# A change to a kernel

A Trainium2 kernel in Tile. Each change is traced through the code before it is run; then its result is given, and at the end why.

## The inputs

From the reference program:

~~~python
D_MODEL = 2048
BATCH = 1
SEQ = 256
DEPTH = 2
N_MIXERS = 2
GLA_HEADS = 4
GLA_DK = D_MODEL // 2
GLA_DV = D_MODEL
GLA_DK_HEAD = GLA_DK // GLA_HEADS
GLA_DV_HEAD = GLA_DV // GLA_HEADS
GLA_RANK = 16
GLA_TAU = 16.0
GLA_CHUNK = 64
FOX_HEADS = 16
FOX_HEAD_DIM = D_MODEL // FOX_HEADS
FOX_Q_BLOCK = 128
D_FF = 5632
CONV_WIDTH = 3
NORM_EPS = 1e-6
MOD_SCALE = 0.1
kernel_name = "hybrid_gla_fox_convffn_adaln"
_drawn_inputs = setup_inputs
def setup_inputs(seed: int = 0) -> dict:
    key = jax.random.key(seed)
    ks = jax.random.split(key, 24)
    n_gla = (DEPTH + 1) // 2
    n_fox = DEPTH // 2
    f32 = jnp.float32
    def w(k, shape, fan_in, scale=1.0):
        return (scale * fan_in ** -0.5) * jax.random.normal(k, shape, f32)
    def gain(k, shape):
        return 1.0 + 0.05 * jax.random.normal(k, shape, f32)
    gla_in = 2 * GLA_DK + 2 * GLA_DV + GLA_RANK
    fox_in = 4 * D_MODEL + FOX_HEADS
    return {
        "x": jax.random.normal(ks[0], (BATCH, SEQ, D_MODEL), f32),
        "c": jax.random.normal(ks[1], (BATCH, D_MODEL), f32),
        "w_mod": w(ks[2], (DEPTH, D_MODEL, 6 * D_MODEL), D_MODEL, MOD_SCALE),
        "b_mod": 0.02 * jax.random.normal(ks[3], (DEPTH, 6 * D_MODEL), f32),
        "norm_mix": gain(ks[4], (DEPTH, D_MODEL)),
        "norm_ffn": gain(ks[5], (DEPTH, D_MODEL)),
        "gla_w_in": w(ks[6], (n_gla, D_MODEL, gla_in), D_MODEL),
        "gla_w_gate": w(ks[7], (n_gla, GLA_RANK, GLA_DK), GLA_RANK),
        "gla_b_gate": 0.1 * jax.random.normal(ks[8], (n_gla, GLA_DK), f32),
        "gla_norm": gain(ks[9], (n_gla, GLA_DV)),
        "gla_w_out": w(ks[10], (n_gla, GLA_DV, D_MODEL), GLA_DV),
        "fox_w_in": w(ks[11], (n_fox, D_MODEL, fox_in), D_MODEL),
        "fox_b_f": 3.0 + 0.5 * jax.random.normal(ks[12], (n_fox, FOX_HEADS), f32),
        "fox_q_norm": gain(ks[13], (n_fox, FOX_HEAD_DIM)),
        "fox_k_norm": gain(ks[14], (n_fox, FOX_HEAD_DIM)),
        "fox_w_out": w(ks[15], (n_fox, D_MODEL, D_MODEL), D_MODEL),
        "ffn_w_up": w(ks[16], (DEPTH, D_MODEL, 2 * D_FF), D_MODEL),
        "ffn_conv_w": w(ks[17], (DEPTH, CONV_WIDTH, 2 * D_FF), CONV_WIDTH),
        "ffn_conv_b": 0.02 * jax.random.normal(ks[18], (DEPTH, 2 * D_FF), f32),
        "ffn_w_down": w(ks[19], (DEPTH, D_FF, D_MODEL), D_FF),
        "norm_final": gain(ks[20], (D_MODEL,)),
    }
def setup_inputs(seed=0):
    import zlib
    import numpy as np
    out = dict(_drawn_inputs(seed))
    spreads = {}
    factors = {'fox_q_norm': 8.0, 'fox_k_norm': 8.0, 'ffn_conv_b': 3.043}
    for name, (base, spread) in spreads.items():
        noise = np.random.default_rng([zlib.crc32(name.encode()), seed]).standard_normal(out[name].shape)
        drawn = base * np.exp(spread * noise) if base else spread * noise
        out[name] = __import__('jax').numpy.asarray(drawn.astype(out[name].dtype))
    for name, factor in factors.items():
        out[name] = (out[name] * factor).astype(out[name].dtype)
    return out
~~~

## The kernel

This version passes the check below. Parts that the changes do not touch are left out, as marked.

~~~python
from collections import deque
from contextlib import ExitStack
import concourse.bass as bass
import concourse.tile as tile
from concourse import mybir
from concourse.masks import make_identity
from concourse._compat import with_exitstack
F32 = mybir.dt.float32
F32R = mybir.dt.float32r
BF16 = mybir.dt.bfloat16
I32 = mybir.dt.int32
AF = mybir.ActivationFunctionType
# ... lines 13 to 15 left out
P = 128
D = 2048
T = 256
TT = T // P
KT = D // P
# ... lines 21 to 23 left out
RANK = 16
CH = 64
GH = 4
FH = 16
SECT = {"sh_m": 0, "sc_m": 1, "g_m": 2, "sh_f": 3, "sc_f": 4, "g_f": 5}
RING = 8
LOOK = 6
AHEAD = 3
WIDE = 4
SLOAD = 100
STAGE = 3
# ... lines 35 to 38 left out
HEAD = 4
# ... lines 40 to 50 left out
PS = (6, 2)
GP0 = 0.9
GP1 = 1.2
NTS = 4
DEFER = True
N5 = 5
MARKS = (4, 9, 16)
# ... lines 58 to 70 stand in the diff
def kernel_body(
    ctx: ExitStack,
    tc: tile.TileContext,
    x, c, w_mod, b_mod, norm_mix, norm_ffn,
    gla_w_in, gla_w_gate, gla_b_gate, gla_norm, gla_w_out,
    fox_w_in, fox_b_f, fox_q_norm, fox_k_norm, fox_w_out,
    ffn_w_up, ffn_conv_w, ffn_conv_b, ffn_w_down, norm_final,
    out,
):
    nc = tc.nc
    const = ctx.enter_context(tc.tile_pool(name="const", bufs=1))
    ring = ctx.enter_context(tc.tile_pool(name="ring", bufs=RING))
    big = ctx.enter_context(tc.tile_pool(name="big", bufs=NBIG))
    accp = ctx.enter_context(tc.tile_pool(name="accp", bufs=2))
    split = ctx.enter_context(tc.tile_pool(name="split", bufs=AHEAD + 1))
    tmp = ctx.enter_context(tc.tile_pool(name="tmp", bufs=2))
    psA = ctx.enter_context(tc.tile_pool(name="psA", bufs=PS[0], space=PSUM))
    psM = ctx.enter_context(tc.tile_pool(name="psM", bufs=PS[1], space=PSUM)) if PS[1] else psA
    cnt = [0]
    order = {"v": None, "f": None, "w": None}
    def nm(s):
        cnt[0] += 1
        return f"{s}_{cnt[0]}"
    def bigt(shape, s="big"):
        return big.tile(shape, F32, tag="s8", name=nm(s))
    def ringt(shape, s="w"):
        return ring.tile(shape, F32, tag="w", name=nm(s))
    def t2(s="t2"):
        return tmp.tile([P, 512], F32, tag="t2", bufs=T2, name=nm(s))
    def t23(s="t2"):
# ... lines 101 to 111 stand in the diff
                order["f"] = None
            order["c"] = nc.scalar.copy(out=hi, in_=src).ins
        with ExitStack() as es:
            if after is not None:
                es.enter_context(tc.issue_after(after))
            order["v"] = nc.vector.tensor_tensor(out=lo, in0=src, in1=hi.bitcast(F32), op=ALU.subtract).ins
        return hi, lo
    def misc():
        return psM.tile([P, 512], F32, tag="m" if PS[1] else "a", name=nm("pm"))
# ... lines 121 to 130 left out
    fill = const.tile([P, 512], BF16, name="fill")
    nc.vector.memset(fill, 1.0)
    epsc = const.tile([P, 1], F32, name="epsc")
# ... lines 134 to 149 left out
    for key, src, cnt_r in (
        ("nmix", norm_mix.rearrange("l (r p) -> (l r) p", p=P), 2 * KT),
        ("nffn", norm_ffn.rearrange("l (r p) -> (l r) p", p=P), 2 * KT),
        ("nfin", norm_final.rearrange("(r p) -> r p", p=P), KT),
        ("gnorm", gla_norm.rearrange("l (r p) -> (l r) p", p=P), KT),
        ("qn", fox_q_norm, 1),
# ... lines 156 to 170 left out
    nc.scalar.activation(cth, craw, AF.Tanh, scale=0.5)
# ... lines 172 to 194 left out
    def load_conv():
        cr = ringt([P, 8, P], "crow")
        nc.sync.dma_start(out=cr[:R88, 0:6, :], in_=ffn_conv_w.rearrange("l t (r p) -> r (l t) p", p=P))
        nc.sync.dma_start(out=cr[:R88, 6:8, :], in_=ffn_conv_b.rearrange("l (r p) -> r l p", p=P))
        def turn(j0):
            def f():
                pc = misc()
                for j in range(4):
# ... lines 203 to 209 stand in the diff
    deferred = []
    resting = deque()
    fin = {}
    startup = {"last": None, "left": SLOAD}
    def sync_load(out, in_):
        with ExitStack() as es:
            if startup["left"] > 0 and startup["last"] is not None:
# ... lines 217 to 219 left out
    def mod_tasks(l, key, f0=0, fn=D, wide=False, defer=False, turn=False):
# ... lines 221 to 225 left out
        def chunk(c0, kt, st):
            def load():
                st[kt] = bigt([P, per, width], "wm") if wide else ringt([P, per, width], "wm")
                src = w_mod[l, kt * P:(kt + per) * P, s * D + c0:s * D + c0 + width]
# ... lines 230 to 254 left out
            def finish():
                m0, mn = c0 // P, width // P
                if defer:
                    pt = psA.tile([P, 512], F32, tag="a", name=nm("pt"))
# ... lines 259 to 261 left out
                    red = pt
                elif turn:
                    red = tmp.tile([P, 8], F32, tag="red", name=nm("red"))
                else:
                    pt = misc()
                    nc.tensor.matmul(pt[:, :4 * mn], quad, st["r"][:, :4 * mn], start=True, stop=True)
                for q0 in range(0, mn if turn else 0, 4):
                    pt = misc()
                    for m in range(min(4, mn - q0)):
                        nc.tensor.transpose(pt[:, m * P:(m + 1) * P], st["a"][:, (q0 + m) * P:(q0 + m + 1) * P],
                                            ident)
                    for m in range(min(4, mn - q0)):
                        blk = pt[:, m * P:(m + 1) * P]
# ... lines 275 to 283 stand in the diff
                                                op=ALU.add)
                if key[:2] == "sc":
                    gsrc = r0["nmix" if key == "sc_m" else "nffn"] + l * KT + m0
                    nc.vector.scalar_tensor_tensor(out=dst, in0=dst, scalar=1.0, in1=vec[:, gsrc:gsrc + mn],
                                                   op0=ALU.add, op1=ALU.mult)
                elif key[0] == "g":
                    nc.vector.tensor_scalar_add(dst, dst, 1.0)
            return load, f
        tasks = []
        for c0 in range(f0, f0 + fn, width):
            st = {}
# ... lines 295 to 297 left out
    def queue(*tasks):
        for t_ in tasks:
            bg.extend(t_)
    def modcol(l, key, m):
        return mod[:, l * 6 + SECT[key], m:m + 1]
    side = deque()
    pace = {"bg": 0.0, "acc": 0.0, "side": 0.0, "sacc": 0.0}
# ... lines 305 to 368 left out
    def bcast_cols(cols, sign=1.0):
# ... lines 370 to 376 left out
    xT = const.tile([P, KT, T], F32, name="xT")
    def fetch_x():
        xs = [bigt([P, D], "xtok") for _ in range(TT)]
        for tt in range(TT):
            nc.sync.dma_start(out=xs[tt], in_=x[0, tt * P:(tt + 1) * P, :])
        return xs
    def load_x(xs, between):
# ... lines 384 to 391 left out
        half_sum()
        with tc.issue_after(between()):
            token_sum(ss["t"][:, 0, :], True, True)
    ss = {}
    def stat(m, end=False):
        if m == 0:
            ss["t"] = tmp.tile([P, 2, T], F32, tag="ss", bufs=1, name=nm("ss"))
# ... lines 399 to 421 stand in the diff
        if first:
            ss["p"] = misc()
        if not fin:
            order["s"] = nc.tensor.matmul(ss["p"][:, :T], onesD, sq, start=first, stop=last, skip_group_check=True).ins
            return
        for tt in range(TT):
            order["s"] = nc.tensor.matmul(ss["p"][:, tt:tt + 1], sq[:, tt * P:(tt + 1) * P], onesD[:, 0:1],
                                          start=(first and tt == 0), stop=(last and tt == 1),
                                          skip_group_check=True).ins
    def table_root(q, src, scale):
        v = tmp.tile([P, 16], F32, tag="rs_v", name=nm("rv"))[:, :4]
        nc.vector.tensor_scalar(out=v, in0=src, scalar1=scale, scalar2=None, op0=ALU.mult)
        root_step(q, v, tmp.tile([P, 16], F32, tag="rs_t", name=nm("rt"))[:, :4])
    def token_rstd(q, n_):
# ... lines 436 to 444 stand in the diff
            top = nk - 1 if block is None else min(b for b in (*block, nk) if b > k) - 1
            while len(made) <= min(k + ahead, top):
                made.append(make(len(made)))
            return made[k]
# ... lines 449 to 492 stand in the diff
        st = {}
        def make(k):
            if k % 4 == 0:
                st["t"] = big.tile([P, 2, 4, T], F32R, tag="s8", name=nm("op"))
            if k % 2 == 0:
                hi, lo = st["t"][:, 0, k % 4:k % 4 + 2, :], st["t"][:, 1, k % 4:k % 4 + 2, :]
                src = tiles[k // 8][:, k % 8:k % 8 + 2, :]
                nc.scalar.copy(out=hi, in_=src)
                nc.vector.tensor_tensor(out=lo, in0=src, in1=hi.bitcast(F32), op=ALU.subtract)
# ... lines 502 to 508 stand in the diff
    gate = {"n": 0}
    fetched = {"load": 0, "split": 0, "use": 0}
    raws, splits = deque(), deque()
    def next_w(kt, cols, hold=None):
        i = fetched["use"]
        assert plan[i][1] == kt and plan[i][3] == tuple(cols), (plan[i][1:], kt, cols)
        fetched["use"] += 1
        run, look = AHEAD if hold is None else hold, LOOK
        if i < STAGE:
            run, look = min(run, STAGE - i), 1
        elif i < NEAR:
# ... lines 520 to 528 stand in the diff
                o = 0
                for c0, cn in cols_:
                    if nk_ == 1:
                        sync_load(wt[:, o:o + cn], w_[kt_ * P:(kt_ + 1) * P, c0:c0 + cn])
                        o += cn
                    else:
                        sync_load(wt[:, :nk_ * cn].rearrange("p (k r) -> p k r", r=cn),
                                  w_[kt_ * P:(kt_ + nk_) * P, c0:c0 + cn].rearrange("(k p) r -> p k r", p=P))
# ... lines 537 to 542 stand in the diff
                    gate["n"] -= 1
                    es.enter_context(tc.issue_after(gate["early"] if gate["n"] > 0 else gate["late"][0]))
                    after = gate["late"][1]
                splits.append(split_w(*raws.popleft(), after))
            fetched["split"] += 1
    def banks():
        return [psA.tile([P, 2, T], F32, tag="a", name=nm("pa")) for _ in range(4)]
# ... lines 550 to 553 left out
    def stream_a(kts, cols, rhs, done=None, base=None):
        ps = banks()
        held = []
        preload([p.rearrange("p j t -> p (j t)") for p in ps], base)
        def mms(m, k, wh, wl, rh, rl, n_=None):
            first, last = base is None and k == kts[0], k == kts[-1]
            ms = slice(m * P, (m + 1) * P)
            o = ps[m // 2][:, m % 2, :]
            for i, (w_, r_) in enumerate(((wh, rh), (wh, rl), (wl, rh))):
                if n_ is None or n_ == i:
# ... lines 564 to 578 stand in the diff
            wh, wl = next_w(k, cols, kts[-1] - k + 1 if tail else None)
            if tail:
                held.append((k, wh, wl, rh, rl))
                continue
# ... lines 583 to 590 stand in the diff
                    for args in held:
                        for m in range(4):
                            mms(m, *args)
                while k == kts[1] and held:
                    args = held.pop(0)
# ... lines 596 to 603 stand in the diff
            tick()
        if done is not None:
            split_to(min(fetched["use"] + 1, len(plan)))
            if len(deferred) > 1:
# ... lines 608 to 635 stand in the diff
                held.clear()
            tick()
        return ps
    def narrow(kts, c0, nn, lhs):
        pa = misc()
        lhs(kts[0])
        nh, nl = next_w(kts[0], [(c0, nn)])
        for k in kts:
            lh, ll = lhs(k)
            cs = slice((k - kts[0]) * nn, (k - kts[0]) * nn + P)
            first, last = k == kts[0], k == kts[-1]
            nc.tensor.matmul(pa[:, :T], nh[:, cs], lh, start=first, stop=False)
            nc.tensor.matmul(pa[:, :T], nh[:, cs], ll, start=False, stop=False)
# ... lines 649 to 667 stand in the diff
    ALL = list(range(KT))
    def log_sigmoid(dst, z, e, bias=None):
        nc.scalar.activation(e, z, AF.Abs)
        nc.scalar.activation(e, e, AF.Exp, scale=-1.0)
        nc.scalar.activation(e, e, AF.Ln, bias=1.0)
        nc.vector.scalar_tensor_tensor(out=dst, in0=z, scalar=0.0, in1=e, op0=ALU.min, op1=ALU.subtract)
    def gla(l, h):
        parts = {}
        pieces = [("a", 6144), ("q", 0), ("k", 1024), ("v0", 2048), ("v1", 3072), ("r0", 4096), ("r1", 5120)]
        def piece(key, kts, c0):
            if key == "a":
                return narrow(kts, c0, RANK, h)
            base = parts.get(key)
# ... lines 681 to 683 left out
        def fold(key, ps):
            if key == "a":
                if key not in parts:
                    parts[key] = tmp.tile([RANK + 1, 3 * P], F32, tag="k1", bufs=1, name="aT")
# ... lines 688 to 702 left out
        for n_ in range(len(BLOCKS) - 1):
            run(ORDERS[n_], ALL[STARTS[n_]:STARTS[n_ + 1]])
        kts = ALL[STARTS[-2]:]
        return kts, pieces, piece, fold, parts
    def gla_rest(l, kts, pieces, piece, fold, parts):
# ... lines 708 to 717 left out
            def f():
                pz = misc()
                nc.tensor.matmul(pz, aT[:, tt * P:(tt + 1) * P], wg[:, hf * 512:(hf + 1) * 512],
                                 start=True, stop=True)
                nc.scalar.copy(out=la[:, tt, hf * 512:(hf + 1) * 512], in_=pz)
# ... lines 723 to 730 left out
            def f():
                pb = misc()
                pb3 = pb.rearrange("p (j t) -> p j t", j=2)
                for j in range(2):
                    for tt in range(TT):
                        nc.tensor.matmul(pb3[:, j, tt * P:(tt + 1) * P], la[:, tt, (f0 + j) * P:(f0 + j + 1) * P],
                                         mgla, start=True, stop=True)
                nc.scalar.activation(eb[:, f0:f0 + 2, :], pb3, AF.Exp)
                nc.scalar.activation(enb[:, f0:f0 + 2, :], pb3, AF.Exp, scale=-1.0)
                bs = t23("bs")
                nc.scalar.copy(out=bs, in_=pb3)
                for j in range(2):
                    b3 = bs[:, j, :192].rearrange("p (n c) -> p n c", c=CH)
                    e3 = ee[:, f0 + j, :].rearrange("p (n c) -> p n c", c=CH)
                    nc.vector.tensor_tensor(out=e3, in0=b3[:, :, CH - 1:CH].to_broadcast([P, 3, CH]), in1=b3,
                                            op=ALU.subtract)
                nc.scalar.activation(ee[:, f0:f0 + 2, :], ee[:, f0:f0 + 2, :], AF.Exp)
            return f
        for tt in range(TT):
# ... lines 750 to 752 left out
        for f0 in range(0, 8, 2):
# ... lines 754 to 762 left out
            def f():
                fs = slice(f0, f0 + 4)
                nc.vector.scalar_tensor_tensor(out=qd[:, fs, :], in0=qd[:, fs, :], scalar=1.0 / 16.0,
                                               in1=eb[:, fs, :], op0=ALU.mult, op1=ALU.mult)
                dec1 = eb[:, fs, 127:128].to_broadcast([P, 4, CH])
                dec2 = eb[:, fs, 191:192].to_broadcast([P, 4, CH])
                nc.vector.tensor_tensor(out=q23[:, fs, 0:64], in0=qd[:, fs, 128:192], in1=dec1, op=ALU.mult)
                nc.vector.tensor_tensor(out=q23[:, fs, 64:128], in0=qd[:, fs, 192:256], in1=dec2, op=ALU.mult)
                nc.vector.tensor_tensor(out=q23[:, fs, 128:192], in0=q23[:, fs, 64:128], in1=dec1, op=ALU.mult)
# ... lines 772 to 777 left out
            def f():
                fs = slice(f0, f0 + 4)
                nc.vector.tensor_tensor(out=kend[:, fs, :], in0=kinv[:, fs, :192], in1=ee[:, fs, :], op=ALU.mult)
                nc.vector.tensor_tensor(out=kinv[:, fs, :], in0=kinv[:, fs, :], in1=enb[:, fs, :], op=ALU.mult)
# ... lines 782 to 847 left out
            def f():
                pb = bcast_cols([grs[:, 2 * hd:2 * hd + 1], grs[:, 2 * hd + 1:2 * hd + 2]])
                m = hd * 4
                o = oT[m // 8][:, m % 8:m % 8 + 4, :]
                nc.vector.tensor_tensor(out=o, in0=o, in1=pb[:, :T].rearrange("p (o t) -> p o t", o=1)
                                        .to_broadcast([P, 4, T]), op=ALU.mult)
# ... lines 854 to 861 left out
        def open_gate(g, b):
            def f():
                r_ = parts["r%d" % g][:, b, :]
                th = t2("th")
                nc.scalar.activation(th, r_, AF.Silu)
                o = oT[g][:, 2 * b:2 * b + 2, :].rearrange("p j t -> p (j t)")
                nc.vector.tensor_tensor(out=o, in0=o, in1=th, op=ALU.mult)
# ... lines 869 to 873 left out
        side.extend(open_gate(0, b) for b in range(4))
        side.extend((normalise(2), normalise(3)))
        side.append(lambda: rhs(0))
        fold("r1", piece("r1", kts, off["r1"]))
        drain_side()
        side.extend(open_gate(1, b) for b in range(4))
        pace["side"], pace["sacc"] = 1.0, 0.0
# ... lines 881 to 891 stand in the diff
        def cums():
            pl = misc()
            for tt in range(TT):
                nc.tensor.transpose(pl[:, tt * FH:(tt + 1) * FH], lf[:, tt * P:(tt + 1) * P], ident[:FH, :FH])
            nc.vector.memset(ltok, 0.0)
            for c0 in (0, 32):
# ... lines 898 to 903 left out
            pn = misc()
            nc.tensor.matmul(pn[:H2, 0:P], ltok[:, 0, :], tri, start=True, stop=True)
            nc.tensor.matmul(pn[:H2, P:T], ltok[:, 0, :], ones, start=True, stop=False)
            nc.tensor.matmul(pn[:H2, P:T], ltok[:, 1, :], tri, start=False, stop=True)
            for cs, src in ((slice(0, P), pn[:H2, 0:P]), (slice(P, 3 * P), pn[:H2, 0:T])):
                nc.scalar.activation(nhl[:, cs], src, AF.Copy, scale=-1.0)
# ... lines 910 to 920 stand in the diff
                    nc.scalar.copy(out=dst, in_=ps[tt * 2 + hf])
        qT = [bigt([P, 8, T], "qT") for _ in range(2)]
        kT = [bigt([P, 8, T], "kT") for _ in range(2)]
        oT = [bigt([P, 8, T], "oTf") for _ in range(2)]
        def qk_group(c0, gain, dst):
            ps = stream_b(ALL, c0, h)
# ... lines 927 to 934 left out
            for b in range(4):
                sq = t2("sqq")
# ... lines 937 to 942 left out
                def f():
                    pt = misc().rearrange("p (j t) -> p j t", j=2)
                    for j in range(2):
                        hh = hp * 2 + j
                        for tt in range(TT):
                            blk = (tt * 2 + hh // 4) * 4 + hh % 4
                            nc.vector.tensor_scalar(out=tok4[:, blk, :], in0=tok4[:, blk, :],
                                                    scalar1=rs[:, blk:blk + 1], scalar2=None, op0=ALU.mult)
                            nc.tensor.transpose(pt[:, j, tt * P:(tt + 1) * P], tok4[:, blk, :], ident)
                    nc.scalar.activation(dst[:, hp * 2:hp * 2 + 2, :], pt, AF.Identity, scale=gain)
# ... lines 953 to 987 left out
        def turn(hd):
            def f():
                s = pts.pop(hd)
                p_ = misc()
                for b in range(3):
                    nc.tensor.transpose(p_[:, b * P:(b + 1) * P], s[:, b * P:(b + 1) * P], ident)
                pts[hd] = t2("pt")[:, :3 * P]
                nc.scalar.copy(out=pts[hd], in_=p_[:, :3 * P])
            return f
        def apply(hd):
            def f():
                pt = pts.pop(hd)
                po = misc()
                nc.tensor.matmul(po[:, 0:T], vt[0][:, hd * P:(hd + 1) * P], pt[:, 0:T], start=True, stop=False)
                nc.tensor.matmul(po[:, P:T], vt[1][:, hd * P:(hd + 1) * P], pt[:, T:3 * P], start=False, stop=True)
                nc.scalar.activation(oT[hd // 8][:, hd % 8, :], po[:, :T], AF.Copy, scale=0.5)
# ... lines 1004 to 1020 left out
            def f():
                o = oT[g][:, 2 * b:2 * b + 2, :]
                nc.vector.scalar_tensor_tensor(out=o, in0=th, scalar=1.0, in1=o, op0=ALU.add, op1=ALU.mult)
# ... lines 1024 to 1041 left out
    def ffn(l, h, first_blocks):
# ... lines 1043 to 1052 left out
            def f():
                y = conv(u, m)
                nc.scalar.activation(u, y, AF.Silu)
            return f
        def val(u, m, sg):
            def f():
                y = conv(u, FT + m)
                nc.vector.tensor_tensor(out=act[m // 8][:, m % 8, :], in0=sg, in1=y, op=ALU.mult)
            return f
        def drain_psum(ps, u=None):
# ... lines 1063 to 1072 left out
        if n_first:
# ... lines 1074 to 1077 left out
            for c0 in groups[:n_first]:
                us[c0] = drain_psum(stream_a(kts, [(c0, 1024)], h))
            rest = ALL[len(kts):]
        for gi, c0 in enumerate(groups):
            if gi < n_first:
                drain_psum(stream_a(rest, [(c0, 1024)], h, base=us[c0].rearrange("p (b j) t -> p b (j t)", j=2)),
                           us[c0])
            else:
                if n_first and gi == n_first:
                    after()
                us[c0] = drain_psum(stream_a(ALL, [(c0, 1024)], h))
# ... lines 1089 to 1095 left out
        u = drain_psum(stream_a(ALL, [(5 * 1024, 512), (DFF + 5 * 1024, 512)], h))
# ... lines 1097 to 1106 left out
    def transpose_out(m, n_):
        for tt in range(TT):
            pt = misc()
            for j in range(n_):
                nc.tensor.transpose(pt[:, j * P:(j + 1) * P], xT[:, m + j, tt * P:(tt + 1) * P], ident)
            cs = slice(m * P, (m + n_) * P)
            nc.vector.tensor_tensor(out=fin["o"][tt][:, cs], in0=pt[:, :n_ * P], in1=fin["g"][:, cs], op=ALU.mult)
    def plan_ffn(l):
# ... lines 1115 to 1119 left out
        for c0 in groups[:n_first]:
            plan_stream(w, ALL[:8], [(c0, 1024)])
        for gi, c0 in enumerate(groups):
            plan_stream(w, ALL[8:] if gi < n_first else ALL, [(c0, 1024)])
        plan_stream(w, ALL, [(5 * 1024, 512), (DFF + 5 * 1024, 512)])
        for g in range(2):
            plan_stream(ffn_w_down[l], range(FT), [(g * 1024, 1024)])
# ... lines 1127 to 1133 stand in the diff
            plan.append((gla_w_in[0], kts[0], len(kts), ((6144, RANK),), False))
        else:
            plan_stream(gla_w_in[0], kts, [(gla_cols[key], 1024)], key[0] == "v")
    for n_, k0 in enumerate(STARTS[:-1]):
        for key in ORDERS[n_]:
            plan_piece(key, ALL[k0:STARTS[n_ + 1]])
# ... lines 1140 to 1147 stand in the diff
    plan_ffn(1)
    early = {}
    def early_load(key, f0, j):
        early[key, f0, j] = wt = bigt([P, 4, HEAD * P], "wm")
        c0 = SECT[key] * D + f0 * P
        src = w_mod[0, 4 * j * P:(4 * j + 4) * P, c0:c0 + HEAD * P]
        sync_load(wt, src.rearrange("(k p) m -> p k m", p=P))
    def early_sum(key, f0, j):
        wt = early.pop((key, f0, j))
        if j == 0:
            early[key, f0] = psA.tile([P, 512], F32, tag="a", name=nm("pe"))
        for g in range(4):
            mm = nc.tensor.matmul(early[key, f0][32 * g:32 * g + 32, :], cz[:, 4 * j + g, :], wt[:, g, :],
                                  start=(j == 0), stop=(j == 3), skip_group_check=True)
        return mm.ins
    def early_finish(key, f0):
        rows_ = t2("er")
        order["f"] = nc.scalar.copy(out=rows_, in_=early.pop((key, f0))).ins
        pt = misc()
# ... lines 1167 to 1169 left out
        dst = mod[:, SECT[key], f0:f0 + HEAD]
        b0 = SECT[key] * KT + f0
# ... lines 1172 to 1176 left out
    todo = [(key, 0, j) for key in ("sc_m", "sh_m") for j in range(4)]
    xs = fetch_x()
    for args in todo[:WIDE]:
# ... lines 1180 to 1189 left out
    for i, args in enumerate(todo):
# ... lines 1191 to 1204 left out
    def staged_h(m):
# ... lines 1206 to 1216 left out
            pace["bg"], pace["acc"] = len(bg + pending) / float(6 * BLOCKS[1] - EASE[1]), 0.0
        if m in need:
            while steps_done[0] < need[m]:
                bg_step()
            flush_resting(True)
        return first_h(m)
    h = lazy(staged_h, KT, 2, MARKS)
# ... lines 1224 to 1230 stand in the diff
    load_conv()
    nc.sync.dma_start(out=bfc, in_=fox_b_f.rearrange("o r -> r o"))
# ... lines 1233 to 1238 stand in the diff
        queue_halves(1, "m")
        pace["bg"] = SLOW
    ffn(0, lazy(make_h(0, "f"), KT, 2, (8,)), (ALL[:8], between, lambda: set_pace(N2)))
    drain_bg()
# ... lines 1243 to 1252 stand in the diff
    token_rstd(rs, 2)
    last = [psA.tile([P, 512], F32, tag="a", name=nm("po")) for _ in range(TT)]
    for m in range(KT - 4, KT):
        for tt in range(TT):
            with tc.issue_after(order["s"]):
                nc.tensor.transpose(last[tt][:, (m % 4) * P:(m % 4 + 1) * P], xT[:, m, tt * P:(tt + 1) * P], ident)
    for m in range(0, KT, 4):
        cs = slice(m * P, (m + 4) * P)
        for tt in range(TT):
            dst = fin["o"][tt][:, cs]
# ... lines 1263 to 1281 left out
    arrays, args = {}, []
# ... lines 1283 to 1286 left out
    for i, (shape, dtype) in enumerate(_OUTS):
# ... lines 1288 to 1293 left out
~~~

## The check

Each version is built for the chip and then run in the instruction-level simulator with its race detector on. The run must end, and the outputs must be finite and agree with the reference within bounds. A version can fail by a data race, a semaphore race, a deadlock, NaN or inf, wrong values, a read of memory that it has not written, or a refusal by the build. The simulator fills memory that was never written with NaN and refuses most reads of bytes that still belong to an earlier tile. Tile gives a tile its slot at its first write; tiles of one tag take their slots in the order in which the code first writes them, while other ready work may be reordered; a deadlock over slots is found when the kernel is built.

## Change 1, to the kernel above

~~~diff
--- before.py
+++ after.py
@@ -58,13 +58,15 @@
 EASE = (4, 5)
 EARLY = 3
 BG0, BG1 = 0.95, 1.0
-N1, N2, N3, N4 = 26, 151, 152, 156
+N1, N2, N3, N4 = 26, 151, 150, 154
 WAIT = 6
 FP = (1.0, 1.2)
 CONV_PACE = 0.7
 ORDERED = ("v",)
 NBIG = 12
-FILL = (8, 16)
+FILL = (0, 7)
+FIRST_ORDER = (0, 2, 1)
+GATE_AT = 5
 HELD = (16, 48)
 WCOLS = 1024 + 64
 @with_exitstack
@@ -101,11 +103,18 @@
         return t2(s).rearrange("p (j t) -> p j t", j=2)
     def t1(s="t1"):
         return tmp.tile([P, T], F32, tag="t1", bufs=T1, name=nm(s))
-    def split_w(src, moving, after=None):
-        n_ = src.shape[-1]
+    def split_pair(n_, moving):
         o1, o2 = (0, 0) if moving else HELD
         hi = split.tile([P, WCOLS], F32R, tag="wh", name=nm("wh"))[:, o1:o1 + n_]
         lo = split.tile([P, WCOLS], F32R, tag="wl", name=nm("wl"))[:, o2:o2 + n_]
+        return hi, lo
+    def split_w(src, moving, after=None):
+        n_ = src.shape[-1]
+        if n_ < 512 and not moving and n_ > 256:
+            st = big.tile([P, 2, 512], F32R, tag="s8", name=nm("nw"))
+            hi, lo = st[:, 0, :n_], st[:, 1, :n_]
+        else:
+            hi, lo = split_pair(n_, moving)
         with ExitStack() as es:
             if order["f"] is not None:
                 es.enter_context(tc.issue_after(order["f"]))
@@ -203,7 +212,7 @@
                     nc.tensor.transpose(pc[:, j * R88:(j + 1) * R88], cr[:R88, j0 + j, :], ident[:R88, :R88])
                 nc.vector.tensor_copy(out=cw[:, j0:j0 + 4, :], in_=pc[:, :4 * R88].rearrange("p (j r) -> p j r", j=4))
             return f
-        side.extend((turn(0), turn(4)))
+        side.extend([lambda: None] * 9 + [turn(0), lambda: None, turn(4)])
     bfc = const.tile([FH, 1], F32, name="bfc")
     mod = const.tile([P, 12, KT], F32, name="mod")
     bg = deque()
@@ -275,9 +284,14 @@
                         nc.scalar.activation(blk, blk, AF.Copy, accum_out=red[:, q0 + m:q0 + m + 1])
                 dst = mod[:, l * 6 + s, m0:m0 + mn]
                 b0 = l * 96 + s * KT + m0
+                if defer:
+                    return lambda: into(dst, red, m0, mn, b0)
+                into(dst, red if turn else pt, m0, mn, b0)
+            def into(dst, red, m0, mn, b0):
                 if defer or turn:
                     nc.vector.tensor_tensor(out=dst, in0=red[:, :mn], in1=bm[:, b0:b0 + mn], op=ALU.add)
                 else:
+                    pt = red
                     for r in range(4):
                         rs_ = slice(32 * r, 32 * r + 32)
                         nc.vector.tensor_tensor(out=dst[rs_, :], in0=pt[rs_, r:4 * mn:4], in1=bm[rs_, b0:b0 + mn],
@@ -399,23 +413,26 @@
             nc.scalar.activation(ss["t"], xT[:, 0:2, :], AF.Square)
             return
         sq = t23("sq")
-        if end and m == KT - 2:
-            for j in range(2):
-                order["a"] = nc.scalar.activation(sq[:, j, :], xT[:, m + j, :], AF.Square).ins
-                token_sum(sq[:, j, :], False, j == 1)
-            return
         order["a"] = nc.scalar.activation(sq, xT[:, m:m + 2, :], AF.Square).ins
         if end and m == KT - NTS - 2:
             warm = tmp.tile([P, 1], F32, tag="warm", bufs=1, name=nm("warm"))
             nc.scalar.activation(warm, sq[:, 0, 0:1], AF.Abs_reciprocal_sqrt, bias=epsc)
-        if end and m >= KT - NTS:
-            if m == KT - NTS:
-                half_sum()
-                token_sum(ss["t"][:, 0, :], True, False)
-            for j in range(2):
-                token_sum(sq[:, j, :], False, False)
+        if end and m == KT - NTS:
+            half_sum()
+            nc.vector.tensor_tensor(out=sq[:, 0, :], in0=sq[:, 0, :], in1=sq[:, 1, :], op=ALU.add)
+            ss["todo"] = [ss["t"][:, 0, :], sq[:, 0, :]]
         else:
             nc.vector.tensor_tensor(out=ss["t"], in0=ss["t"], in1=sq, op=ALU.add)
+    def last_stat(m):
+        if m % 2 == 0:
+            ss["q"] = t23("sq")
+        sq = ss["q"][:, m % 2, :]
+        order["a"] = nc.scalar.activation(sq, xT[:, m, :], AF.Square).ins
+        ss["todo"].append(sq)
+        if m == KT - 1:
+            with tc.issue_after(order["m"]):
+                for i, sq in enumerate(ss["todo"]):
+                    token_sum(sq, i == 0, i == len(ss["todo"]) - 1)
     def half_sum():
         nc.vector.tensor_tensor(out=ss["t"][:, 0, :], in0=ss["t"][:, 0, :], in1=ss["t"][:, 1, :], op=ALU.add)
     def token_sum(sq, first, last):
@@ -436,9 +453,11 @@
         root_step(q, ss["p"][:, :n_], t1("ra")[:, :n_])
     def root_step(q, src, t):
         order["r"] = nc.scalar.activation(q, src, AF.Abs_reciprocal_sqrt, bias=epsc).ins
+        refine(q, src, t)
+    def refine(q, src, t):
         nc.vector.scalar_tensor_tensor(out=t, in0=src, scalar=EPS, in1=q, op0=ALU.add, op1=ALU.mult)
         nc.vector.scalar_tensor_tensor(out=t, in0=t, scalar=-0.5, in1=q, op0=ALU.mult, op1=ALU.mult)
-        nc.vector.scalar_tensor_tensor(out=q, in0=t, scalar=1.5, in1=q, op0=ALU.add, op1=ALU.mult)
+        return nc.vector.scalar_tensor_tensor(out=q, in0=t, scalar=1.5, in1=q, op0=ALU.add, op1=ALU.mult).ins
     def lazy(make, nk, ahead, block=None):
         made = []
         def get(k, ahead=ahead):
@@ -449,44 +468,94 @@
         return get
     def make_h(l, kind):
         rb = tmp.tile([P, T + 48], F32, tag="rb", bufs=1, name=nm("rb"))[:, :T]
-        token_rstd(rb, T)
-        with tc.issue_after(order["s"]):
-            n_fill = (FILL[0] if deferred else FILL[1]) if (l, kind) != (0, "m") else 0
-            while deferred:
-                deferred.pop(0)()
-            if n_fill:
-                pw = misc()
-                for _ in range(n_fill):
-                    nc.tensor.matmul(pw, fill[:, :P], fill, start=True, stop=True)
         st = {}
+        lead = (l, kind) != (0, "m")
         starts = {(0, "m"): STARTS, (0, "f"): (0, 8)}.get((l, kind), (0,))
+        def cols(m):
+            return modcol(l, "sc_" + kind, m), modcol(l, "sh_" + kind, m)
+        def first_part(m, on_act):
+            t = t1("hn")
+            sc, sh = cols(m)
+            ins = nc.vector.tensor_tensor(out=t, in0=xT[:, m, :], in1=rb, op=ALU.mult).ins
+            hi = st["t"][:, 0, m, :]
+            if on_act:
+                return nc.scalar.activation(hi, t, AF.Identity, scale=sc, bias=sh).ins, ins
+            with tc.issue_after(ins):
+                return nc.vector.tensor_scalar(out=hi, in0=t, scalar1=sc, scalar2=sh, op0=ALU.mult, op1=ALU.add).ins
+        def begin():
+            st["t"] = big.tile([P, 2, 4, T], F32R, tag="s8", name=nm("h"))
+            src, (hi, lo), half = second_split()
+            with tc.issue_after(order["a"]):
+                cast = half(0)[0]
+            order["u"] = order["v"]
+            src_p = ss["p"][:, :T]
+            with tc.issue_after(cast):
+                root = nc.scalar.activation(rb, src_p, AF.Abs_reciprocal_sqrt, bias=epsc).ins
+            with tc.issue_after(order["u"]):
+                edge = first_part(0, False)
+            with tc.issue_after(root):
+                cast = nc.scalar.copy(out=hi[:, 512:], in_=src[:, 512:]).ins
+            with tc.issue_after(edge):
+                with tc.issue_after(cast):
+                    st["hot"], edge = first_part(1, True)
+            with tc.issue_after(edge):
+                refine(rb, src_p, t1("ra"))
+            st["late"] = (src, hi, lo)
+            with tc.issue_after(order["s"]):
+                n_fill = FILL[0] if deferred else FILL[1]
+                st["into"] = [deferred.pop(0)() for _ in range(len(deferred))]
+                if n_fill:
+                    pw = misc()
+                    for _ in range(n_fill):
+                        nc.tensor.matmul(pw, fill[:, :P], fill, start=True, stop=True)
+            fresh["h"] = 4
+        if lead:
+            begin()
+        else:
+            token_rstd(rb, T)
         def make(m):
-            if m % 4 == 0:
+            if m % 4 == 0 and (m or not lead):
                 st["t"] = big.tile([P, 2, 4, T], F32R, tag="s8", name=nm("h"))
             t = t1("hn")
-            sc, sh = modcol(l, "sc_" + kind, m), modcol(l, "sh_" + kind, m)
+            sc, sh = cols(m)
             hi, lo = st["t"][:, 0, m % 4, :], st["t"][:, 1, m % 4, :]
             nc.vector.tensor_tensor(out=t, in0=xT[:, m, :], in1=rb, op=ALU.mult)
+            if lead and m < 2:
+                nc.vector.tensor_scalar(out=t, in0=t, scalar1=sc, scalar2=sh, op0=ALU.mult, op1=ALU.add)
+                ins = nc.vector.tensor_tensor(out=lo, in0=t, in1=hi.bitcast(F32), op=ALU.subtract).ins
+                if m == 0:
+                    w_, wh_, wl_ = st.pop("late")
+                    with tc.issue_after(ins):
+                        nc.vector.tensor_tensor(out=wl_[:, 512:], in0=w_[:, 512:], in1=wh_[:, 512:].bitcast(F32),
+                                                op=ALU.subtract)
+                else:
+                    with tc.issue_after(ins):
+                        for f in st.pop("into"):
+                            f()
+                    st["low"] = ins
+                return hi, lo
             hot = nc.scalar.activation(hi, t, AF.Identity, scale=sc, bias=sh).ins
             with ExitStack() as es:
                 if m == 1 and order["w"] is not None:
                     es.enter_context(tc.issue_after(order["w"]))
                     order["w"] = None
-                if m - max(b for b in starts if b <= m) < 4:
+                if m - max(b for b in starts if b <= m) < 4 and not (lead and m < 8):
                     nc.vector.tensor_scalar(out=t, in0=t, scalar1=sc, scalar2=sh, op0=ALU.mult, op1=ALU.add)
                 else:
                     nc.scalar.activation(t, t, AF.Identity, scale=sc, bias=sh)
             ins = nc.vector.tensor_tensor(out=lo, in0=t, in1=hi.bitcast(F32), op=ALU.subtract).ins
-            if m == 0 and (l, kind) == (0, "m"):
+            if m == 0:
                 with tc.issue_after(ins):
                     split_to(1, 2)
                     with tc.issue_after(hot):
                         split_to(2, 2)
                 order["w"] = order["v"]
             if m in starts:
-                fresh["h"] = True
+                fresh["h"] = 1
             if m == 1:
                 gate["n"], gate["early"], gate["late"] = AHEAD, order["r"], (hot, ins)
+            elif lead and m == 2:
+                gate["n"], gate["early"], gate["late"] = 2, st["hot"], (hot, st["low"])
             return hi, lo
         return make
     def raw_operand(tiles, nk):
@@ -502,7 +571,7 @@
             return st["t"][:, 0, k % 4, :], st["t"][:, 1, k % 4, :]
         return lazy(make, nk, 2)
     plan = []
-    fresh = {"h": False}
+    fresh = {"h": 0}
     def plan_stream(w, kts, cols, moving=False):
         for kt in kts:
             plan.append((w, kt, 1, tuple(cols), moving))
@@ -520,9 +589,22 @@
             look = 2
         split_to(min(i + 1 + run, len(plan)), look)
         return splits.popleft()
-    def split_to(end, look=LOOK):
-        while fetched["split"] < end:
-            while fetched["load"] < min(fetched["split"] + look, len(plan)):
+    def second_split():
+        load_to(fetched["split"] + LOOK)
+        assert fetched["split"] == fetched["use"] + 1
+        fetched["split"] += 1
+        src, mov = raws.popleft()
+        hi, lo = split_pair(src.shape[-1], mov)
+        splits.append((hi, lo))
+        def half(i):
+            cs = slice(512 * i, 512 * i + 512)
+            a = nc.scalar.copy(out=hi[:, cs], in_=src[:, cs]).ins
+            order["v"] = nc.vector.tensor_tensor(out=lo[:, cs], in0=src[:, cs], in1=hi[:, cs].bitcast(F32),
+                                                 op=ALU.subtract).ins
+            return a, order["v"]
+        return src, (hi, lo), half
+    def load_to(end):
+            while fetched["load"] < min(end, len(plan)):
                 w_, kt_, nk_, cols_, mov_ = plan[fetched["load"]]
                 fetched["load"] += 1
                 wt = ringt([P, 1024])
@@ -537,6 +619,9 @@
                         nc.vector.memset(wt[:, nk_ * cn:nk_ * cn + P - cn], 0.0)
                         o = nk_ * cn + P - cn
                 raws.append((wt[:, :o], mov_))
+    def split_to(end, look=LOOK):
+        while fetched["split"] < end:
+            load_to(fetched["split"] + look)
             with ExitStack() as es:
                 after = None
                 if gate["n"] > 0:
@@ -564,15 +649,15 @@
                     mm = nc.tensor.matmul(o, w_[:, ms], r_, start=(first and i == 0 and m % 2 == 0),
                                           stop=last and i == 2, skip_group_check=True)
             return mm.ins
-        def by_part(ms, args):
+        def by_part(ms, *parts):
             edge = None
-            for n_ in range(3):
+            for args, n_ in parts:
                 with ExitStack() as es:
                     if edge is not None:
                         es.enter_context(tc.issue_after(edge))
                     for m in ms:
-                        last_ = mms(m, *args, n_)
-                    edge = last_
+                        edge_ = mms(m, *args, n_)
+                    edge = edge_
         for k in kts:
             rh, rl = rhs(k)
             tail = done is not None and k in kts[-TAIL:]
@@ -583,8 +668,8 @@
             if base is not None and k in kts[:2]:
                 held.append((k, wh, wl, rh, rl))
                 if k == kts[1] and fresh["h"]:
-                    fresh["h"] = False
-                    by_part(range(4), held[0])
+                    fresh["h"] = 0
+                    by_part(range(4), *((held[0], i) for i in range(3)))
                     for m in range(4):
                         mms(m, *held[1])
                 elif k == kts[1]:
@@ -596,8 +681,14 @@
                     for m in range(4, 8):
                         mms(m, *args)
             elif fresh["h"]:
-                fresh["h"] = False
-                by_part(range(8), (k, wh, wl, rh, rl))
+                args = (k, wh, wl, rh, rl)
+                fresh["h"] -= 1
+                if fresh["h"] == 3:
+                    held.append(args)
+                elif fresh["h"] == 2:
+                    by_part(range(8), *lead_parts(held.pop(), args))
+                else:
+                    by_part(range(8), *((args, i) for i in (FIRST_ORDER if kts[0] == 0 and k else (0, 1, 2))))
             else:
                 for m in range(8):
                     mms(m, k, wh, wl, rh, rl)
@@ -608,28 +699,50 @@
                 deferred.pop(0)()
             for m in range(8):
                 for args in held:
-                    mms(m, *args)
-                if m % 2 == 1:
-                    done(m // 2, ps)
+                    order["m"] = mms(m, *args)
+                done(m, ps)
         return ps
-    def stream_b(kts, c0, lhs, base=None):
+    def lead_parts(a, b):
+        return (a, 0), (a, 2), (b, 0), (a, 1), (b, 2), (b, 1)
+    def stream_b(kts, c0, lhs, base=None, extra=None):
         ps = [b.rearrange("p j t -> p (j t)") for b in banks()]
         preload(ps, base)
         held = []
-        def mms(tt, k, wh, wl, lh, ll):
+        def mms(tt, k, wh, wl, lh, ll, n_=None):
             first, last = base is None and k == kts[0], k == kts[-1]
             ts_ = slice(tt * P, (tt + 1) * P)
             for hf in range(2):
                 hs_ = slice(hf * 512, (hf + 1) * 512)
                 o = ps[tt * 2 + hf]
-                nc.tensor.matmul(o, lh[:, ts_], wh[:, hs_], start=first, stop=False, skip_group_check=True)
-                nc.tensor.matmul(o, ll[:, ts_], wh[:, hs_], start=False, stop=False, skip_group_check=True)
-                nc.tensor.matmul(o, lh[:, ts_], wl[:, hs_], start=False, stop=last, skip_group_check=True)
+                for i, (l_, w_) in enumerate(((lh, wh), (ll, wh), (lh, wl))):
+                    if n_ is None or n_ == i:
+                        mm = nc.tensor.matmul(o, l_[:, ts_], w_[:, hs_], start=first and i == 0, stop=last and i == 2,
+                                              skip_group_check=True)
+            return mm.ins
+        def by_part(*parts):
+            edge = None
+            for args, n_ in parts:
+                with ExitStack() as es:
+                    if edge is not None:
+                        es.enter_context(tc.issue_after(edge))
+                    for tt in range(TT):
+                        edge_ = mms(tt, *args, n_)
+                    edge = edge_
         for k in kts:
             lh, ll = lhs(k)
             wh, wl = next_w(k, [(c0, 1024)])
             held.append((k, wh, wl, lh, ll))
-            if base is None or k != kts[0]:
+            if extra is not None:
+                extra(k)
+            if base is None and fresh["h"]:
+                fresh["h"] -= 1
+                if fresh["h"] == 2:
+                    by_part(*lead_parts(*held))
+                    held.clear()
+                elif fresh["h"] < 2:
+                    by_part(*((held[0], i) for i in FIRST_ORDER))
+                    held.clear()
+            elif base is None or k != kts[0]:
                 for tt in range(TT):
                     for args in held:
                         mms(tt, *args)
@@ -649,19 +762,21 @@
             nc.tensor.matmul(pa[:, :T], nl[:, cs], lh, start=False, stop=last)
         return pa
     def residual(l, key, m0):
-        def done(pair, ps):
-            for j in range(2):
-                m = m0 + 2 * pair + j
-                nc.vector.scalar_tensor_tensor(out=xT[:, m, :], in0=ps[pair][:, j, :], scalar=modcol(l, key, m),
-                                               in1=xT[:, m, :], op0=ALU.mult, op1=ALU.add)
-            stat(m0 + 2 * pair, m0 > 0)
-            if fin and m0 and 0 < pair < 3:
+        def done(i, ps):
+            pair, j, m = i // 2, i % 2, m0 + i
+            nc.vector.scalar_tensor_tensor(out=xT[:, m, :], in0=ps[pair][:, j, :], scalar=modcol(l, key, m),
+                                           in1=xT[:, m, :], op0=ALU.mult, op1=ALU.add)
+            if m >= KT - 2:
+                last_stat(m)
+            elif j == 1:
+                stat(m0 + 2 * pair, m0 > 0)
+            if fin and m0 and 0 < pair < 3 and j == 1:
                 transpose_out(m0 + 2 * pair - 2, 2)
         return done
     def add_residual(l, key, kts, rhs):
         ps = stream_a(kts, [(0, 1024)], rhs)
-        for pair in range(4):
-            residual(l, key, 0)(pair, ps)
+        for m in range(8):
+            residual(l, key, 0)(m, ps)
         if l == 1 and key == "g_f":
             prepare_out()
         stream_a(kts, [(1024, 1024)], rhs, residual(l, key, 8))
@@ -881,11 +996,8 @@
         set_pace(N1)
         add_residual(l, "g_m", ALL, rhs)
     def fox(l, h):
-        pf = narrow(ALL, 4 * D, FH, h)
         lf = t1("lf")[:FH, :]
         lfe = t1("lfe")[:FH, :]
-        nc.vector.tensor_scalar(out=lf, in0=pf[:FH, :T], scalar1=bfc, scalar2=None, op0=ALU.add)
-        log_sigmoid(lf, lf, lfe)
         cumt = tmp.tile([P, 2, FH], F32, tag="cumt", bufs=1, name="cumt")
         nhl = tmp.tile([H2, 3 * P], F32R, tag="k1", bufs=1, name="nhl")
         ltok = tmp.tile([P, 2, H2], F32, tag="ltok", bufs=1, name="ltok")
@@ -910,11 +1022,26 @@
                 lo = nhl[32:H2, cs]
                 nc.vector.scalar_tensor_tensor(out=lo, in0=src[32:H2], scalar=-1.0, in1=lo.bitcast(F32),
                                                op0=ALU.mult, op1=ALU.subtract)
-        side.append(cums)
         pace["side"], pace["sacc"] = 1.0, 0.0
         vt = [bigt([P, D], "v") for _ in range(TT)]
+        gates = {}
+        def gate_part(k):
+            if k < GATE_AT:
+                return
+            if k == GATE_AT:
+                gates["w"], gates["p"] = next_w(0, [(4 * D, FH)]), misc()
+            for kk in range(0 if k == GATE_AT else k, k + 1):
+                gh, gl = h(kk)
+                cs = slice(kk * FH, kk * FH + P)
+                for i, (w_, r_) in enumerate(((gates["w"][0], gh), (gates["w"][0], gl), (gates["w"][1], gh))):
+                    nc.tensor.matmul(gates["p"][:, :T], w_[:, cs], r_, start=(kk == 0 and i == 0),
+                                     stop=(kk == KT - 1 and i == 2), skip_group_check=True)
         for g in range(2):
-            ps = stream_b(ALL, 2 * D + g * 1024, h)
+            ps = stream_b(ALL, 2 * D + g * 1024, h, extra=gate_part if g == 0 else None)
+            if g == 0:
+                nc.vector.tensor_scalar(out=lf, in0=gates["p"][:FH, :T], scalar1=bfc, scalar2=None, op0=ALU.add)
+                log_sigmoid(lf, lf, lfe)
+                side.append(cums)
             for tt in range(TT):
                 for hf in range(2):
                     dst = vt[tt][:, g * 1024 + hf * 512:g * 1024 + (hf + 1) * 512]
@@ -1127,7 +1254,7 @@
     def queue_halves(l, kind):
         for f0 in (0, 1024):
             for key in ("sc_", "sh_"):
-                queue(mod_tasks(l, key + kind, f0, 1024, defer=f0 > 0 and DEFER))
+                queue(mod_tasks(l, key + kind, f0, 1024, defer=f0 > 0 and key == "sh_"))
     gla_cols = {"q": 0, "k": 1024, "v0": 2048, "v1": 3072, "r0": 4096, "r1": 5120}
     def plan_piece(key, kts):
         if key == "a":
@@ -1140,8 +1267,10 @@
     for g in range(2):
         plan_stream(gla_w_out[0], ALL, [(g * 1024, 1024)])
     plan_ffn(0)
+    plan_stream(fox_w_in[0], ALL[:GATE_AT + 1], [(2 * D, 1024)], True)
     plan.append((fox_w_in[0], 0, KT, ((4 * D, FH),), False))
-    for c0 in (2 * D, 2 * D + 1024, 0, D, 1024, D + 1024, 3 * D, 3 * D + 1024):
+    plan_stream(fox_w_in[0], ALL[GATE_AT + 1:], [(2 * D, 1024)], True)
+    for c0 in (2 * D + 1024, 0, D, 1024, D + 1024, 3 * D, 3 * D + 1024):
         plan_stream(fox_w_in[0], ALL, [(c0, 1024)], c0 < 3 * D)
     for g in range(2):
         plan_stream(fox_w_out[0], ALL, [(g * 1024, 1024)])
@@ -1224,7 +1353,7 @@
     args = gla(0, h)
     queue(mod_tasks(0, "g_m", turn=True))
     queue(mod_tasks(0, "sc_f", 0, 1024, turn=True))
-    queue(mod_tasks(0, "sh_f", 0, 1024, defer=True))
+    queue(mod_tasks(0, "sh_f", 0, 1024, turn=True))
     pace["bg"] = BG0
     gla_rest(0, *args)
     drain_bg()
@@ -1233,6 +1362,7 @@
     queue(mod_tasks(0, "sc_f", 1024, 1024))
     queue(mod_tasks(0, "sh_f", 1024, 1024))
     set_pace(8 * FIRST[0] - N5)
+    pace["acc"] = -2.0
     def between():
         drain_bg()
         queue(mod_tasks(0, "g_f"))
@@ -1243,10 +1373,12 @@
     queue(mod_tasks(1, "g_m"))
     queue_halves(1, "f")
     set_pace(N3)
+    pace["acc"] = -2.0
     fox(1, lazy(make_h(1, "m"), KT, 2))
     drain_bg()
     queue(mod_tasks(1, "g_f"))
     set_pace(N4)
+    pace["acc"] = -2.0
     ffn(1, lazy(make_h(1, "f"), KT, 2), None)
     assert fetched["use"] == len(plan) and not side and not bg and not pending
     rs = tmp.tile([P, 2], F32, tag="tq", name=nm("tq"))
~~~

### Trace

1. Hunks in order.
 - Constants: N3, N4, FILL=(0,7), FIRST_ORDER, GATE_AT.
 - `split_pair`/`split_w`: non-moving weights of 257 to 511 columns go to a `big` tile, tag `s8`.
 - `load_conv`: 12 entries in `side`, ten of them empty.
 - `finish`/`into`: a deferred finish returns a lambda.
 - `stat`/`last_stat`: sums are collected in `ss["todo"]` and reduced after m=15.
 - `refine`, `make_h.begin`: an early hi for m=0,1, a half-split second weight, `fresh["h"]=4`.
 - `second_split`/`load_to`; `by_part`, `lead_parts` in `stream_a` and `stream_b`.
 - `residual` per m; fox gate inside the first v stream; the plan order; defer and pace edits.

2. Deferred work. `return lambda: into(...)` is useless unless called. `begin` keeps it in `st["into"]`, and `make(1)` runs it. The other caller is `if len(deferred) > 1: deferred.pop(0)()` in `stream_a`, which would drop the lambda and leave `mod` unwritten. Can two be pending? `queue_halves` now defers only `f0 > 0 and key == "sh_"`, and layer 0's `sh_f` became `turn=True`. `into` handles `red` of 8 columns, and `accp` has bufs=2, which held the two deferred halves before, so a 1024-wide half is one task. One is pending at most, and `begin` empties the list each time. The pop never fires. The `sc` scaling sits inside `into`, so it still runs for the undeferred sections. `pt = red` makes `pt` local only there.

3. The statistics. For m0=8, `done` is called for m=8..15: `stat(8)`, `stat(10)`, `stat(12)`, then `last_stat(14)`, `last_stat(15)`. At 12 = KT-NTS the list is set to two entries; 14 and 15 add two. The four cover m=0..11 (t), 12+13, 14, 15. `token_sum` gets first at i=0 and last at i=3. For m0=0 no m reaches 14, and `end` is False. `order["m"]` is set by the matmuls before `done`. All sixteen columns are counted once.

4. Reading half a bank. `done(m, ps)` for even m has VectorE read `ps[pair][:, 0, :]` while `mms(m+1)` writes the other half of that 2 KiB bank. The Trainium skill says a PE write against a VectorE read in one bank and quadrant raises a collision. Both are accesses to one psA tile, and Tile orders any same-bank pair of two engines in a tensor, so the m+1 matmuls wait. Those matmuls carry no start unless `k == kts[0]`, so no bits are cleared. The sum for m is complete: `held` is run through for that m first. The chip allows a read in the middle of a group when synchronised.

5. `second_split`'s assert wants split == use+1. The last stream ends with `split_to(min(fetched["use"] + 1, len(plan)))`; in the tail, `hold` is `kts[-1] - k + 1`, so the target is always E+1, with E the end of the stream. Before the tail it is i+4, at most E+1 when TAIL is 2 or more. TAIL is left out; holding TAIL plus one tiles in four split slots suits 3. No `next_w` stands between that stream and the three lead `make_h` calls. The second entry is 1024 wide each time: ffn up, or `(2 * D, 1024)` for fox.

6. Who writes the second weight? `half(0)` writes hi and lo [0:512], `begin` writes hi[:, 512:], and `make(0)` writes `wl_[:, 512:]` through `st.pop("late")`. `get(0)` makes 0, 1, 2 before any matmul of that stream. Widths fit: 48+1024 = 1072 of 1088.

7. The early hi. `first_part` uses rb before refinement; `make(0)` and `make(1)` recompute t with the refined rb and store lo = t - hi. hi + lo is the exact value up to lo's rounding, whatever hi was. `refine` overwrites rb after those reads, a tracked WAR, and edge `issue_after(edge)` agrees with it. Edges: cast, root, mult(0), cast 2, hot(1), refine. Each runs forward, and no cycle shows. Both hi columns lie in `st["t"]`, which `make(0)` does not reallocate because of `(m or not lead)`.

8. `fresh`. `begin` sets 4; lead `make(0)` returns before `fresh["h"] = 1`. k=0: 3, held; k=1: 2, `lead_parts`; k=2: 1; k=3: 0; k=4 normal. In `lead_parts` (a,0) comes first, so start=True precedes every other write in each bank, and each of a and b has parts 0, 1, 2 once. Parts are chained by `issue_after`. `stream_b` clears held at k=1, 2 and 3. For gla, `fresh` is 1. In ffn(0), m=8 sets 1.

9. Split slots: bufs=4. At k=1 the split of index 4 needs index 0's slot, whose matmuls are written later. Do they depend on index 4? They need indices 0 and 1 and h 0 and 1 only; the gate edges (`early`=hot, `late`=(hot, low)) point to earlier work, and n=2 matches the two splits made by `next_w` at k=0. The slot comes free.

10. Fox gate. The plan is 6 entries, the narrow one, 10 entries. At k=5, `next_w(0, [(4 * D, FH)])` meets plan index 6, kt 0, matching columns. Its width is 256+112 = 368, so it goes to `s8` and does not pin a split slot for eleven trips. At k=5 kk runs 0..5, then one each up to 15, columns 240:368. Start is at kk=0 i=0, stop at kk=15 i=2. h tiles stay live, since later streams reuse them. `gates["p"]` holds one of two psM slots; other users take the second in turn and nothing feeding the gate waits for them. In `s8`: h 4, gate 1, vt 2; the later qT, kT and oT tiles come with the gate tile already released. lf is written before `side.append(cums)`.

11. Conv turns: `side` is a FIFO, and they stay ahead of anything appended later; crow pins one ring slot of 8 longer. How `tick` drains is left out. Pace: in ffn(1), 176 up ticks plus 44 down precede the first g_f read; N4=154 plus the -2 debt, about 10 ticks if g_f is some 32 steps, ends near 164. Fox is followed by `drain_bg()`.

12. Operands: VectorE writes F32R to SBUF as it already does for lo, and the two pointer scalars share fp32. PSUM in `begin`: one psA for the deferred finish beside four banks, of six.

13. No fault was found. The riskiest new access is the even-m read of a half-finished bank, closed by same-bank ordering on the one tile `ps[pair]`; next is the dropped lambda, closed by deferring only one section. What remains is the left-out pacing and TAIL. The forecast is a pass.

Verdict before the run: it passes the check (chance of passing: 83 in 100).

### Result

The version passed the check.

## Why change 1 passed

A near version read memory that it had not written, or went out of bounds:

~~~text
RuntimeError: Attempt to read data for sbuf tensor mod_133 (id: 27) accessed memory that's uninitialized
~~~

From that version to this one:

~~~diff
--- before.py
+++ after.py
@@ -1354,5 +1354,5 @@
     queue(mod_tasks(0, "g_m", turn=True))
     queue(mod_tasks(0, "sc_f", 0, 1024, turn=True))
-    queue(mod_tasks(0, "sh_f", 0, 1024, defer=True))
+    queue(mod_tasks(0, "sh_f", 0, 1024, turn=True))
     pace["bg"] = BG0
     gla_rest(0, *args)
~~~

The easiest place to break is when the first `h` columns of layer 0's FFN read `mod`. `begin()` calls `first_part(0, False)` and `first_part(1, True)`, which use `modcol(l, "sc_" + kind, m)` and `modcol(l, "sh_" + kind, m)` for m=0 and 1. Only later does it call `deferred.pop(0)()`, which now returns a lambda instead of writing `mod`. That lambda writes `mod` in `make(1)`, through `st.pop("into")`, after both `lo` columns are made.

A deferred section is therefore safe only if its columns are not read before then. `sh_f` with f0=0 and 1024 wide covers columns 0 to 7, which include 0 and 1. This version queues it with `turn=True`, so `finish` calls `into` at once and `drain_bg()` runs before `make_h(0, "f")`. `queue_halves` defers only `f0 > 0`, columns 8 to 15, first read at m=8.

The near version differs in that one line, `defer=True`. Its message, an uninitialized read of `mod_133`, fits: likely `first_part(0, False)` reading `sh` (the message names no instruction). The older kernel could defer this section because `while deferred: deferred.pop(0)()` wrote `mod` before any `make`. The rule comes from the code's order and the stated check on unwritten memory.

On a chip. No chip run of this version is shown, and a pass in the simulator leaves that open.

The trace in hindsight. The forecast was right. 

Step 2 came nearest: it followed the lambda from `begin` to `make(1)` and noted that layer 0's `sh_f` became `turn=True`. It used that only to count pending tasks. It did not ask which columns a deferred section covers, or that `first_part` reads columns 0 and 1 before `into`. Step 13 thus closed the lambda risk with "deferring only one section", while the near version also deferred one section there and failed.

Step 2's task width and `accp` use, step 5's TAIL, and step 11's `tick` and pace (about 10 ticks, ending near 164) rested on left-out lines. The pass does not confirm these values; it shows only that no fault came of them in the simulator, nor of the slots of step 9 and the half-bank reads of step 4.

To carry over. When a change splits a deferred write into a late store and also adds earlier reads, list the columns each deferred section covers and compare them with every read before the store. Counting pending tasks is not enough.
